# Expert 2's W3 load in two halves: its waits, its semaphore count, and the filler matmuls before the expert loop

A Trainium2 kernel in raw Bass, reviewed for correctness before it was run.

## The reference

~~~python
import jax
import jax.numpy as jnp
from jax import lax
import numpy as np
D_MODEL = 1024
BATCH = 1
SEQ = 512
DEPTH = 1
RWKV_HEADS = 8
RWKV_HEAD = 64
RWKV_WIDTH = RWKV_HEADS * RWKV_HEAD
DECAY_LORA = 64
AAA_LORA = 64
GATE_LORA = 128
RWKV_COLS = 3 * RWKV_WIDTH + DECAY_LORA + AAA_LORA + GATE_LORA
RWKV_SPLITS = [RWKV_WIDTH, 2 * RWKV_WIDTH, 3 * RWKV_WIDTH,
               3 * RWKV_WIDTH + DECAY_LORA, 3 * RWKV_WIDTH + DECAY_LORA + AAA_LORA]
DECAY_SCALE = 0.606531
LN_X_EPS = 64e-5
ATT_HEADS = 8
ATT_HEAD = 64
ATT_WIDTH = ATT_HEADS * ATT_HEAD
ATT_COLS = 3 * ATT_WIDTH
MOBA_BLOCK = 256
MOBA_TOPK = 3
Q_BLOCK = 128
ROPE_THETA = 10000.0
GATE_COLS = 2 * D_MODEL
IN_COLS = RWKV_COLS + ATT_COLS + GATE_COLS
N_GROUPS = 4
EXPERTS_PER_GROUP = 8
N_EXPERTS = N_GROUPS * EXPERTS_PER_GROUP
EXPERT_TOPK = 2
D_EXPERT = D_MODEL // 2
NORM_EPS = 1e-6
NEG_INF = -1e30
kernel_name = 'hybrid_rwkv7_moba_hmoe'
def rms_norm(x, g, eps=NORM_EPS):
    xf = x.astype(jnp.float32)
    y = xf * lax.rsqrt(jnp.mean(xf * xf, axis=-1, keepdims=True) + eps)
    return (y * g.astype(jnp.float32)).astype(x.dtype)
def token_shift(z, mu):
    z_prev = jnp.pad(z, ((0, 0), (1, 0), (0, 0)))[:, :-1]
    return z + (z_prev - z) * mu
def rope(x, positions):
    half = x.shape[-1] // 2
    inv_freq = ROPE_THETA ** (-jnp.arange(half, dtype=jnp.float32) / half)
    ang = positions[:, None] * inv_freq[None, :]
    cos = jnp.cos(ang)[None, :, None, :]
    sin = jnp.sin(ang)[None, :, None, :]
    xf = x.astype(jnp.float32)
    x1, x2 = xf[..., :half], xf[..., half:]
    return jnp.concatenate([x1 * cos - x2 * sin, x2 * cos + x1 * sin], axis=-1).astype(x.dtype)
def rwkv7_time_mix(z, mu_shift, w0, w_lora_up, a0, a_lora_up, g_lora_up,
                   k_k, k_a, r_k, lnx_g, lnx_b):
    f32 = jnp.float32
    out_dtype = z.dtype
    B, S, _ = z.shape
    H, N = RWKV_HEADS, RWKV_HEAD
    z = token_shift(z.astype(f32), mu_shift.astype(f32))
    r, k, v, dw, da, dg = jnp.split(z, RWKV_SPLITS, axis=-1)
    log_w = -DECAY_SCALE * jax.nn.sigmoid(w0.astype(f32) + jnp.tanh(dw) @ w_lora_up.astype(f32))
    a = jax.nn.sigmoid(a0.astype(f32) + da @ a_lora_up.astype(f32))
    g = jax.nn.sigmoid(dg) @ g_lora_up.astype(f32)
    def heads(t):
        return t.reshape(B, S, H, N)
    kk = heads(k * k_k.astype(f32))
    kk = kk / jnp.maximum(jnp.sqrt(jnp.sum(kk * kk, axis=-1, keepdims=True)), 1e-12)
    k = heads(k * (1.0 + (a - 1.0) * k_a.astype(f32)))
    r, v, a, w = heads(r), heads(v), heads(a), heads(jnp.exp(log_w))
    def step(state, inp):
        r_t, w_t, k_t, v_t, a_t, b_t = inp
        sa = jnp.einsum('bhij,bhj->bhi', state, a_t)
        state = (state * w_t[:, :, None, :] + sa[..., None] * b_t[:, :, None, :]
                 + v_t[..., None] * k_t[:, :, None, :])
        y_t = jnp.einsum('bhij,bhj->bhi', state, r_t)
        return state, y_t
    xs = tuple(jnp.moveaxis(t, 1, 0) for t in (r, w, k, v, -kk, kk * a))
    s0 = jnp.zeros((B, H, N, N), f32)
    _, ys = lax.scan(step, s0, xs)
    y = jnp.moveaxis(ys, 0, 1)
    mean = jnp.mean(y, axis=-1, keepdims=True)
    var = jnp.mean(jnp.square(y - mean), axis=-1, keepdims=True)
    yn = ((y - mean) * lax.rsqrt(var + LN_X_EPS)).reshape(B, S, H * N)
    yn = yn * lnx_g.astype(f32) + lnx_b.astype(f32)
    bonus = (jnp.sum(r * k * r_k.astype(f32), axis=-1, keepdims=True) * v).reshape(B, S, H * N)
    return ((yn + bonus) * g).astype(out_dtype)
def moba_attention(z, q_norm_g, k_norm_g):
    f32 = jnp.float32
    B, S, _ = z.shape
    H, hd = ATT_HEADS, ATT_HEAD
    q, k, v = jnp.split(z, 3, axis=-1)
    q = q.reshape(B, S, H, hd)
    k = k.reshape(B, S, H, hd)
    v = v.reshape(B, S, H, hd)
    q = rms_norm(q, q_norm_g)
    k = rms_norm(k, k_norm_g)
    pos = jnp.arange(S, dtype=f32)
    q = rope(q, pos)
    k = rope(k, pos)
    n_blk = -(-S // MOBA_BLOCK)
    s_pad = n_blk * MOBA_BLOCK
    padw = ((0, 0), (0, s_pad - S), (0, 0), (0, 0))
    q = jnp.pad(q, padw).transpose(0, 2, 1, 3)
    k = jnp.pad(k, padw).transpose(0, 2, 1, 3)
    v = jnp.pad(v, padw).transpose(0, 2, 1, 3)
    kb = k.reshape(B, H, n_blk, MOBA_BLOCK, hd)
    vb = v.reshape(B, H, n_blk, MOBA_BLOCK, hd)
    k_mean = jnp.mean(kb.astype(f32), axis=3)
    gate = jnp.einsum('bhsd,bhnd->bhsn', q.astype(f32), k_mean)
    q_blk = jnp.arange(s_pad) // MOBA_BLOCK
    past = jnp.arange(n_blk)[None, :] < q_blk[:, None]
    gate = jnp.where(past, gate, NEG_INF)
    n_sel = min(MOBA_TOPK, n_blk)
    top_val, top_idx = lax.top_k(gate, n_sel)
    top_ok = top_val > 0.5 * NEG_INF
    n_qc = s_pad // Q_BLOCK
    def to_chunks(t):
        t = t.reshape((B, H, n_qc, Q_BLOCK) + t.shape[3:])
        t = jnp.moveaxis(t, 2, 1)
        return t.reshape((B * n_qc, H, Q_BLOCK) + t.shape[4:])
    qc, ic, oc = to_chunks(q), to_chunks(top_idx), to_chunks(top_ok)
    b_ids = jnp.repeat(jnp.arange(B, dtype=jnp.int32), n_qc)
    c_ids = jnp.tile(jnp.arange(n_qc, dtype=jnp.int32), B)
    h_ids = jnp.arange(H)[:, None, None]
    scale = ATT_HEAD ** -0.5
    def attend(args):
        q_c, idx_c, ok_c, b, ci = args
        kbb = kb[b]
        vbb = vb[b]
        k_sel = kbb[h_ids, idx_c]
        v_sel = vbb[h_ids, idx_c]
        s_sel = jnp.einsum('hqd,hqnld->hqnl', q_c, k_sel).astype(f32) * scale
        s_sel = jnp.where(ok_c[..., None], s_sel, NEG_INF).reshape(H, Q_BLOCK, n_sel * MOBA_BLOCK)
        own = (ci * Q_BLOCK) // MOBA_BLOCK
        k_own = lax.dynamic_index_in_dim(kbb, own, axis=1, keepdims=False)
        v_own = lax.dynamic_index_in_dim(vbb, own, axis=1, keepdims=False)
        s_own = jnp.einsum('hqd,hld->hql', q_c, k_own).astype(f32) * scale
        q_pos = ci * Q_BLOCK + jnp.arange(Q_BLOCK)
        k_pos = own * MOBA_BLOCK + jnp.arange(MOBA_BLOCK)
        s_own = jnp.where(k_pos[None, None, :] <= q_pos[None, :, None], s_own, NEG_INF)
        p = jax.nn.softmax(jnp.concatenate([s_sel, s_own], axis=-1), axis=-1).astype(v_own.dtype)
        p_sel = p[..., :n_sel * MOBA_BLOCK].reshape(H, Q_BLOCK, n_sel, MOBA_BLOCK)
        p_own = p[..., n_sel * MOBA_BLOCK:]
        return (jnp.einsum('hqnl,hqnld->hqd', p_sel, v_sel)
                + jnp.einsum('hql,hld->hqd', p_own, v_own))
    out = lax.map(attend, (qc, ic, oc, b_ids, c_ids))
    out = out.reshape(B, n_qc, H, Q_BLOCK, hd).transpose(0, 1, 3, 2, 4).reshape(B, s_pad, H * hd)
    return out[:, :S]
def hierarchical_moe(h, w_rg, b_rg, w_re, b_re, w1, w3, w2):
    f32 = jnp.float32
    B, S, D = h.shape
    T = B * S
    ht = h.reshape(T, D)
    p_group = jax.nn.softmax((ht @ w_rg + b_rg).astype(f32), axis=-1)
    pg_top, g_idx = lax.top_k(p_group, 1)
    e_logits = (ht @ w_re + b_re).astype(f32).reshape(T, N_GROUPS, EXPERTS_PER_GROUP)
    e_logits = jnp.take_along_axis(e_logits, g_idx[:, :, None], axis=1)[:, 0]
    p_exp = jax.nn.softmax(e_logits, axis=-1)
    pe_top, e_idx = lax.top_k(p_exp, EXPERT_TOPK)
    weights = pg_top * pe_top / jnp.sum(pe_top, axis=-1, keepdims=True)
    expert = g_idx * EXPERTS_PER_GROUP + e_idx
    flat = expert.reshape(-1)
    order = jnp.argsort(flat)
    tok = order // EXPERT_TOPK
    sizes = jnp.bincount(flat, length=N_EXPERTS).astype(jnp.int32)
    xs = ht[tok]
    hid = jax.nn.silu(lax.ragged_dot(xs, w1, sizes)) * lax.ragged_dot(xs, w3, sizes)
    ys = lax.ragged_dot(hid, w2, sizes) * weights.reshape(-1)[order][:, None].astype(h.dtype)
    out = jax.ops.segment_sum(ys, tok, num_segments=T)
    return out.reshape(B, S, D)
def setup_inputs(seed: int = 0) -> dict:
    key = jax.random.key(seed)
    ks = jax.random.split(key, 32)
    f32 = jnp.float32
    L = DEPTH
    def nrm(k, shape, scale):
        return jax.random.normal(k, shape, f32) * scale
    def gain(k, shape):
        return 1.0 + 0.05 * jax.random.normal(k, shape, f32)
    return {
        'x': nrm(ks[0], (BATCH, SEQ, D_MODEL), 1.0),
        'c': nrm(ks[1], (BATCH, D_MODEL), 1.0),
        'w_ada': nrm(ks[2], (L, D_MODEL, 6 * D_MODEL), 0.02),
        'b_ada': nrm(ks[3], (L, 6 * D_MODEL), 0.02),
        'ln1_g': gain(ks[4], (L, D_MODEL)),
        'ln2_g': gain(ks[5], (L, D_MODEL)),
        'w_in': nrm(ks[6], (L, D_MODEL, IN_COLS), D_MODEL ** -0.5),
        'mu_shift': jax.random.uniform(ks[7], (L, RWKV_COLS), f32, 0.1, 0.9),
        'w0': jax.random.uniform(ks[8], (L, RWKV_WIDTH), f32, -5.0, 1.0),
        'w_lora_up': nrm(ks[9], (L, DECAY_LORA, RWKV_WIDTH), 0.1),
        'a0': nrm(ks[10], (L, RWKV_WIDTH), 0.5),
        'a_lora_up': nrm(ks[11], (L, AAA_LORA, RWKV_WIDTH), 0.1),
        'g_lora_up': nrm(ks[12], (L, GATE_LORA, RWKV_WIDTH), GATE_LORA ** -0.5),
        'k_k': 0.85 + 0.05 * jax.random.normal(ks[13], (L, RWKV_WIDTH), f32),
        'k_a': gain(ks[14], (L, RWKV_WIDTH)),
        'r_k': nrm(ks[15], (L, RWKV_HEADS, RWKV_HEAD), 0.1),
        'lnx_g': gain(ks[16], (L, RWKV_WIDTH)),
        'lnx_b': nrm(ks[17], (L, RWKV_WIDTH), 0.01),
        'q_norm_g': gain(ks[18], (L, ATT_HEAD)),
        'k_norm_g': gain(ks[19], (L, ATT_HEAD)),
        'w_br_rwkv': nrm(ks[20], (L, RWKV_WIDTH, D_MODEL), RWKV_WIDTH ** -0.5),
        'w_br_moba': nrm(ks[21], (L, ATT_WIDTH, D_MODEL), ATT_WIDTH ** -0.5),
        'w_out': nrm(ks[22], (L, D_MODEL, D_MODEL), D_MODEL ** -0.5),
        'w_rg': nrm(ks[23], (L, D_MODEL, N_GROUPS), D_MODEL ** -0.5),
        'b_rg': nrm(ks[24], (L, N_GROUPS), 0.01),
        'w_re': nrm(ks[25], (L, D_MODEL, N_EXPERTS), D_MODEL ** -0.5),
        'b_re': nrm(ks[26], (L, N_EXPERTS), 0.01),
        'w1': nrm(ks[27], (L, N_EXPERTS, D_MODEL, D_EXPERT), D_MODEL ** -0.5),
        'w3': nrm(ks[28], (L, N_EXPERTS, D_MODEL, D_EXPERT), D_MODEL ** -0.5),
        'w2': nrm(ks[29], (L, N_EXPERTS, D_EXPERT, D_MODEL), D_EXPERT ** -0.5),
    }
def reference(x, c, w_ada, b_ada, ln1_g, ln2_g, w_in, mu_shift, w0, w_lora_up, a0,
              a_lora_up, g_lora_up, k_k, k_a, r_k, lnx_g, lnx_b, q_norm_g, k_norm_g,
              w_br_rwkv, w_br_moba, w_out, w_rg, b_rg, w_re, b_re, w1, w3, w2):
    for l in range(DEPTH):
        mod = jnp.einsum('bd,de->be', jax.nn.silu(c), w_ada[l]) + b_ada[l]
        shift1, scale1, gate1, shift2, scale2, gate2 = jnp.split(mod[:, None, :], 6, axis=-1)
        h = rms_norm(x, ln1_g[l]) * (1.0 + scale1) + shift1
        z = jnp.einsum('bsd,de->bse', h, w_in[l])
        z_rwkv = z[..., :RWKV_COLS]
        z_att = z[..., RWKV_COLS:RWKV_COLS + ATT_COLS]
        z_gate = z[..., RWKV_COLS + ATT_COLS:]
        y_a = rwkv7_time_mix(z_rwkv, mu_shift[l], w0[l], w_lora_up[l], a0[l], a_lora_up[l],
                             g_lora_up[l], k_k[l], k_a[l], r_k[l], lnx_g[l], lnx_b[l])
        y_b = moba_attention(z_att, q_norm_g[l], k_norm_g[l])
        g_a, g_b = jnp.split(jax.nn.sigmoid(z_gate), 2, axis=-1)
        merged = (g_a * jnp.einsum('bsc,cd->bsd', y_a, w_br_rwkv[l])
                  + g_b * jnp.einsum('bsc,cd->bsd', y_b, w_br_moba[l]))
        x = x + gate1 * jnp.einsum('bsd,de->bse', merged, w_out[l])
        h2 = rms_norm(x, ln2_g[l]) * (1.0 + scale2) + shift2
        x = x + gate2 * hierarchical_moe(h2, w_rg[l], b_rg[l], w_re[l], b_re[l], w1[l], w3[l], w2[l])
    return x
_drawn_inputs = setup_inputs
def setup_inputs(seed=0):
    import zlib
    import numpy as np
    out = dict(_drawn_inputs(seed))
    spreads = {}
    factors = {'ln1_g': 3.628,
     'w_lora_up': 3.454,
     'k_k': 35.168,
     'k_a': 3.467,
     'lnx_g': 37.351,
     'lnx_b': 64.0,
     'q_norm_g': 8.0,
     'k_norm_g': 8.0,
     'b_rg': 60.736,
     'b_re': 64.0,
     'ln2_g': 8.0,
     'w_rg': 2.943,
     'w_re': 2.944,
     'w1': 2.732}
    for name, (base, spread) in spreads.items():
        noise = np.random.default_rng([zlib.crc32(name.encode()), seed]).standard_normal(out[name].shape)
        drawn = base * np.exp(spread * noise) if base else spread * noise
        out[name] = jnp.asarray(drawn.astype(out[name].dtype))
    for name, factor in factors.items():
        out[name] = (out[name] * factor).astype(out[name].dtype)
    return out
~~~

## The kernel before

This version passed the check below.

Parts that the change does not touch are left out, as marked.

~~~python
import numpy as np
import concourse.bass as bass
from concourse import mybir
from contextlib import ExitStack
P = 128
SEQ, D = 512, 1024
TT = SEQ // P
KT = D // P
HD = 64
HEADS = 8
W = HEADS * HD
CT = W // P
RW_COLS, ATT_COLS = 3 * W + 256, 3 * W
CH = 64
NCH = SEQ // CH
DECAY = 0.606531
LN_X_EPS, NORM_EPS = 64e-5, 1e-6
NEXP, GROUPS, EPG = 32, 4, 8
DE = D // 2
SLOTS = 64
MAXOV = 15
NPASS = NEXP + MAXOV
NEG = -1e30
BIG_INDEX = 1 << 20
def shape_constants():
# ... lines 26 to 55 left out
    for k, v in parts.items():
        at[k] = (cols, v.shape[1])
        cols += v.shape[1]
    return np.ascontiguousarray(np.concatenate([np.asarray(v, np.float32) for v in parts.values()], 1)), at
CONSTS, CONST_AT = shape_constants()
VECS = [("mu_shift", 14)] + [(n, CT) for n in ("w0", "a0", "k_k", "k_a", "r_k", "lnx_g", "lnx_b")] + [("b_ada", 2 * KT), ("ln1_g", KT), ("c", KT)]
VEC_AT = {n: (sum(k for _, k in VECS[:i]), k) for i, (n, k) in enumerate(VECS)}
VEC_COLS = sum(k for _, k in VECS)
def hybrid_layer(nc, A, out):
    f32, f32r, i32, u32, bf16 = mybir.dt.float32, mybir.dt.float32r, mybir.dt.int32, mybir.dt.uint32, mybir.dt.bfloat16
    ALU, ACT, AX = mybir.AluOpType, mybir.ActivationFunctionType, mybir.AxisListType
    IOA = bass.IndirectOffsetOnAxis
    ctx = ExitStack()
    with ctx:
        def sem(name):
            return ctx.enter_context(nc.semaphore(name))
        def pool_of(stack):
            return lambda name, shape, dt=f32: stack.enter_context(nc.sbuf_tensor(name, shape, dt))
        keep = pool_of(ctx)
        consts = keep("consts", [P, CONSTS.shape[1]])
        NRING = 3
        NADA = 6
# ... lines 78 to 88 left out
        banks = [ctx.enter_context(nc.psum_tensor(f"banks{i}", [P, 2, 512], f32)) for i in range(4)]
        bank = [banks[i // 2][:, i % 2, :] for i in range(8)]
        def const(name, parts=P):
            at, n = CONST_AT[name]
            return consts[0:parts, at:at + n]
        ident = const("ident")
        first = ExitStack()
# ... lines 96 to 114 left out
        ADA_ORDER = [0, 2, 1, 3]
        ada_turn = ADA_ORDER.index
        def ada_acc(n):
            at = ada_turn(n)
            tiles_of = ((2, 2), (2, 3)) if at % 2 == 0 else ((3, 2), (3, 1))
            return [tokm[:, t, i, :, :].rearrange("p a b -> p (a b)") for t, i in tiles_of]
        xp = [ring[:, 2, i, :] for i in range(8)]
        xs = [x[:, i // 2, 512 * (i % 2):512 * (i % 2) + 512] for i in range(8)]
# ... lines 123 to 127 left out
        def group_part(k, at, n, heads=4):
            return flat[:, 3072 * k + at:3072 * k + at + n].rearrange("p (h n) -> p h n", h=heads)
        NG = 4
        FORMS = [flat[:, 3072 * k:3072 * k + 1024].rearrange("p (f h n) -> p f h n", f=4, h=4) for k in range(NG)]
        INV, INVT = ([group_part(k, at, 256) for k in range(NG)] for at in (1024, 1280))
        PP, XX, WU, HH = ([group_part(k, at, n) for k in range(NG)] for at, n in ((1536, 256), (1792, 256), (2048, 512), (2560, 256)))
        GG, QQ = PP, INV
        HH_OF = [flat[:, 6144 * i:6144 * i + 6144].rearrange("p (g n) -> p g n", g=2)[:, :, 2560:2816] for i in range(2)]
        STATE = xs[0].rearrange("p (h n) -> p h n", h=HEADS)
        DECAYS = x[:, 0:3, :].rearrange("p t d -> p (t d)")[:, 512:2560].rearrange("p (s h n) -> p s h n", s=TT, h=HEADS)
# ... lines 138 to 142 left out
        PROB = [flat[:, 4096 + 1024 * b:5120 + 1024 * b].rearrange("p (o n) -> p o n", o=2) for b in range(2)]
        PROBT = [flat[:, 6144 + 1024 * b:7168 + 1024 * b].rearrange("p (o n) -> p o n", o=2) for b in range(2)]
# ... lines 145 to 147 left out
        NUNIT = HEADS // 2 * TT
# ... lines 149 to 154 left out
        NSLOT = 3
# ... lines 156 to 168 left out
        W1_IN = [w_ab[:, :], w_tok[:, 1, :], w_ring[:, 4, :]]
        W3_IN = [w_tok[:, 0, :], w_ring[:, 1, :], w_qkv[:, :]]
        W2_IN = [w_ring[:, 2, :], w_ring[:, 3, :], w_ring[:, 0, :]]
        w13_view = lambda flat: flat.rearrange("p (k n) -> p k n", k=KT)
        w2_view = lambda flat: flat.rearrange("p (k n) -> p k n", k=4)
        h2 = W3_IN[2].rearrange("p (t n) -> p t n", t=TT)
        h2T = (ada_buf[:, 0:4, :], picked[:, :, :].rearrange("p b (a n) -> p (b a) n", n=SEQ))
        ys = mod[0:SLOTS, 2:6, :].rearrange("p (b a) n -> p b (a n)", b=2)
# ... lines 177 to 179 left out
        NR = GROUPS + NEXP
        w_route, b_route = rt[:, 0:KT * NR].rearrange("p (k n) -> p k n", n=NR), rt[:, 288:288 + NR]
        L = rt[:, 324:324 + TT * NR].rearrange("p (t n) -> p t n", n=NR)
# ... lines 183 to 201 left out
        h2_table = nc.dram_tensor("h2_table", [SEQ, D], f32).ap()
        LAST_PAIR, LAST = NEXP // 2 - 1, NEXP - 1
# ... lines 204 to 209 left out
        SCALED_X, TURNED_X, WHOLE_H = TT + 2, 2 * TT + 2, 2 * TT + 2 + KT
# ... lines 211 to 223 left out
        s_late, ssq2, var2, h2_v = (sem(n) for n in (
            "s_late", "ssq2", "var2", "h2_v"))
        h2_stored, h2t_mm, h2t_a, logit_mm, picks_v, rank_mm = (sem(n) for n in (
            "h2_stored", "h2t_mm", "h2t_a", "logit_mm", "picks_v", "rank_mm"))
        exp_in, exp_out, fresh_v, slots_v, slots_mm, gather_v = (sem(n) for n in (
            "exp_in", "exp_out", "fresh_v", "slots_v", "slots_mm", "gather_v"))
        w1_in, w3_in, w2_in = ([sem(f"{n}_in{c}") for c in range(NSLOT)] for n in ("w1", "w3", "w2"))
        rows_in, xt_mm, xt_a = [sem(f"rows_in{b}") for b in range(2)], sem("xt_mm"), sem("xt_a")
        up_mm, silu_done, hid_v, ht_mm, ht_a, w2_mm = (sem(n) for n in (
# ... lines 233 to 240 left out
        past, w2_last, up_quarter = sem("past"), sem("w2_last"), sem("up_quarter")
        w13_turn = lambda e: 16 * (e // NSLOT + 1) + (48 if e % NSLOT == 0 and e else 0)
        s_lora_w, s_act_in = sem("s_lora_w"), sem("s_act_in")
        lora_mm, prep_mm, prep_a = sem("lora_mm"), sem("prep_mm"), sem("prep_a")
# ... lines 245 to 257 left out
        FIRST = [("ada", 0, R1), ("ada", 2, T0), ("z", 0, R0), ("ada", 1, ZR), ("z", 1, QF), ("ada", 3, R2), ("z", 2, R0), ("z", 3, QF), ("att", 0, R1),
                 ("z", 4, R0), ("att", 1, R0), ("att", 2, MF), ("att", 3, R1), ("att", 4, R0), ("att", 5, MF)]
        FREE_FOR = {("z", 1): (first_turned, KT), ("z", 2): (z_mm, 2), ("z", 3): (z_mm, 5), ("att", 0): (ada_in, 2), ("z", 4): (z_mm, 8),
                    ("att", 1): (z_mm, 14), ("att", 3): (att_mm, 2), ("att", 4): (att_mm, 4), ("att", 5): (att_mm, 6)}
        BUF_OF = {(kind, n): v for kind, n, v in FIRST}
        NTH_OF = {(kind, n): sum(w == v for _, _, w in FIRST[:i]) + 1 for i, (kind, n, v) in enumerate(FIRST)}
        Z_N = [256] + [384] * 4
        MIX_AT = {("z", n): KT * sum(Z_N[:n]) for n in range(5)}
# ... lines 266 to 269 left out
        def first_view(kind, n):
            if kind == "ada":
                return flat_of[BUF_OF[kind, n]].rearrange("p (k n) -> p k n", k=KT)
            return flat_of[BUF_OF[kind, n]][:, 0:KT * mix_n(kind, n)].rearrange("p (k n) -> p k n", k=KT)
        def parts_view(kind, n):
            size, buf = KT * mix_n(kind, n), BUF_OF[kind, n]
            lo = part_of[buf][:, 0:size]
            hi = part_of[buf][:, 4096 - 2048:4096] if kind == "att" else part_of[MF][:, 0:size] if buf == R0 else part_of[QF][:, 3072:3072 + size]
            return tuple(f.rearrange("p (k n) -> p k n", k=KT) for f in (hi, lo))
        items = []
        w_gate = A["w_gate"].rearrange("(k p) n -> p k n", p=P)
        N_BEFORE_MERGE = len(items)
# ... lines 282 to 288 left out
        def slot_view(i, k=KT):
            return slot_flat(slot_of[i]).rearrange("p (k n) -> p k n", k=k)
        def slot_flat(v, ring=ring, tokm=tokm):
            return (ring[:, v, :, :].rearrange("p k n -> p (k n)") if v < NRING else
                    tokm[:, (0, 2)[v - NRING]:(2, 4)[v - NRING], :, :, :].rearrange("p t c a b -> p (t c a b)"))
        CUT = [(N_BEFORE_MERGE + i, slot, free) for i, slot, free in ((1, 0, 0), (2, 1, 0), (4, 2, KT), (5, 3, KT), (6, 2, KT + 4), (7, 1, 2 * KT))]
        CUT_H_AT = (9, 11)
        NORM_AT = (1, 3)
        CUT_OF = {c[0]: n for n, c in enumerate(CUT)}
        CUT_AFTER = {0: 1, KT - 2: 2, KT + 1: 3, KT + 5: 4}
        Z_CUTS = 2 * 5 + KT + 2 * 6
# ... lines 300 to 304 left out
        def cut_views(i):
            return tuple(slot_flat(v, ring_r, tokm_r).rearrange("p (k n) -> p k n", k=KT) for v in (CUT[CUT_OF[i]][1], slot_of[i]))
        h_hi, h_lo = x_r[:, :, :], hT_r[:, :, :]
        m_hi, m_lo = hT_r[:, :, :], zr_r[:, 0:KT, :]
# ... lines 309 to 316 left out
        BR_CUT_AT = (4, 6, 8, 10)
        Y_CUT_AT = (12, 13)
        Z_TILES = [12, 13] + [4 * a + ct for ct in range(CT) for a in (1, 0, 2)]
        z_bank = lambda j: bank[(4, 5, 6, 7, 3)[j] if j < 5 else 4 + (j - 5) % 3]
        ADA_LD_AT = [0] * (NADA // 2) + [sum(w == v for _, _, w in FIRST) for v in (ZR, QF, MF)]
        ADA_Q = (22, 38, 54, 64)
        block = ctx.enter_context(nc.Block())
        @block.sync
        def _(sp):
            for t in range(TT):
                sp.dma_start(x[:, t, :], A["x"][P * t:P * t + P, :]).then_inc(s_sum[t], 16)
            for kind, n, buf in FIRST:
                if (kind, n) in FREE_FOR:
                    sp.wait_ge(*FREE_FOR[kind, n])
                src = w_ada[:, :, 512 * n:512 * n + 512]
                if kind != "ada":
                    src = A["w_mix"][:, MIX_AT[kind, n]:MIX_AT[kind, n] + KT * mix_n(kind, n)].rearrange("p (k n) -> p k n", k=KT)
                if (kind, n) == ("ada", 2):
                    sp.dma_start(first_view(kind, n)[:, 0:4, :], src[:, 0:4, :]).then_inc(ring_in[buf], 16)
                    sp.dma_start(first_view(kind, n)[:, 4:KT, :], src[:, 4:KT, :]).then_inc(s_ada2, 16)
                    continue
                sp.dma_start(first_view(kind, n), src).then_inc(ring_in[buf], 16)
                if (kind, n) == ("ada", 3):
                    sp.dma_start(lora_wa[0:64, :], A["w_lora_up"]).then_inc(s_lora_w, 16)
                    sp.dma_start(lora_wa[64:128, :], A["a_lora_up"]).then_inc(s_lora_w, 16)
            sp.wait_ge(h_whole, 2)
            sp.dma_start(lora_g, A["g_lora_up"]).then_inc(s_lora_w, 16)
            def ada_pieces(first, last):
                for q in range(first, last):
                    if q >= NADA:
                        sp.wait_ge(ada_used, q - NADA + 1)
                    n, k = 4 + q // KT, q % KT
                    sp.dma_start(ada_buf[:, q % NADA, :], w_ada[:, k, 512 * n:512 * n + 512]).then_inc(ada_ld[q % NADA], 16)
            for i, (src, _, _) in enumerate(items):
                before = last_in_slot[i]
                if before is not None:
                    sp.wait_ge(items[before][1], items[before][2])
                if i == N_BEFORE_MERGE:
                    sp.wait_ge(gn_mm, 1)
                if i == N_BEFORE_MERGE + 2:
                    sp.wait_ge(gn_done, CT)
                    sp.dma_start(w_route[:, :, 0:GROUPS], A["w_rg"].rearrange("(k p) n -> p k n", p=P)).then_inc(s_late, 16)
                    sp.dma_start(w_route[:, :, GROUPS:NR], A["w_re"].rearrange("(k p) n -> p k n", p=P)).then_inc(s_late, 16)
                    sp.dma_start(b_route[:, 0:GROUPS], A["b_rg"].partition_broadcast(P)).then_inc(s_late, 16)
                    sp.dma_start(b_route[:, GROUPS:NR], A["b_re"].partition_broadcast(P)).then_inc(s_late, 16)
                    sp.wait_ge(pv_out, NUNIT)
                if i in (N_BEFORE_MERGE + 3, N_BEFORE_MERGE + 5):
                    sp.wait_ge(mg_mm, 4 if i == N_BEFORE_MERGE + 3 else KT)
                    if i == N_BEFORE_MERGE + 5:
                        sp.dma_start(ln2_bc, A["ln2_g"].partition_broadcast(P)).then_inc(s_late, 16)
                if i == N_BEFORE_MERGE + 7:
                    sp.wait_ge(mg_mm, 2 * KT)
                    sp.dma_start(x[:, :, :], A["x"].rearrange("(t p) d -> p t d", p=P)).then_inc(s_late, 16)
                k, n = src.shape[1:]
                dst = slot_view(i)[:, 0:k, 0:n] if n <= 512 else slot_view(i, k)
                sp.dma_start(dst, src).then_inc(ring_in[slot_of[i]], 16)
                if i in (2, 4, 5, 6):
                    at = (2, 4, 5, 6).index(i)
                    ada_pieces(ADA_Q[at - 1] if at else 0, ADA_Q[at])
            w1_src, w3_src = (A[n].rearrange("e (p k) n -> e p (k n)", k=KT) for n in ("w1", "w3"))
            w2_src = A["w2"].rearrange("e (p k) n -> e p (k n)", k=4)
            def load_w13(e):
                c = e % NSLOT
                if e == NSLOT:
                    for q in range(4):
                        piece = slice(1024 * q, 1024 * q + 1024)
                        if q < 3:
                            sp.wait_ge(up_quarter, q + 1)
                        else:
                            sp.wait_ge(up_mm, 1)
                        sp.dma_start(W1_IN[c][:, piece], w1_src[e][:, piece]).then_inc(w1_in[c], 16)
                        sp.dma_start(W3_IN[c][:, piece], w3_src[e][:, piece]).then_inc(w3_in[c], 16)
                    return
                if e > NSLOT:
                    sp.wait_ge(up_mm, e - NSLOT + 1)
                sp.dma_start(W1_IN[c], w1_src[e]).then_inc(w1_in[c], 16)
                if e == 1:
                    sp.wait_ge(out_mm, 2 * TT)
                elif e == 2:
                    load_w2(2)
                    for b in range(2):
                        sp.wait_ge(rows_in[b], 16)
                    sp.wait_ge(h2t_mm, KT)
                sp.dma_start(W3_IN[c], w3_src[e]).then_inc(w3_in[c], 16)
            def load_w2(e):
                c = e % NSLOT
                if e == 0:
                    sp.wait_ge(out_mm, TT)
                elif e >= NSLOT:
                    sp.wait_ge(w2_mm, e - NSLOT + 1)
                sp.dma_start(W2_IN[c], w2_src[e]).then_inc(w2_in[c], 16)
            load_w13(0)
            load_w2(0)
            for e in range(1, NEXP):
                load_w13(e)
                if e < LAST - 1 and e != 2:
                    load_w2(e)
                elif e == LAST:
                    load_w2(LAST - 1)
                    sp.wait_ge(w2_mm, LAST - NSLOT + 1)
                    for half, landed in ((slice(0, 2048), w2_in[LAST % NSLOT]), (slice(2048, 4096), w2_last)):
                        sp.dma_start(W2_IN[LAST % NSLOT][:, half], w2_src[LAST][:, half]).then_inc(landed, 16)
            n_over = sp.value_load(passes[0:1, 0:1], min_val=0, max_val=MAXOV)
            with sp.If(n_over > 0):
                with sp.Fori(0, n_over) as j:
                    sp.wait_ge(ov_ready, j + 1)
                    e = sp.value_load(passes[0:1, bass.ds(j + 1, 1)], min_val=0, max_val=NEXP - 1)
                    for dst, src, landed in ((W1_IN[0], w1_src, ov_in), (W3_IN[0], w3_src, ov_in), (W2_IN[0], w2_src, ov_in)):
                        sp.dma_start(dst, src[bass.ds(e, 1)].rearrange("e p n -> (e p) n")).then_inc(landed, 16)
            for n in range(2):
                for t in range(TT):
                    sp.wait_ge(s_final, TT * n + t + 1)
                    sp.dma_start(out[P * t:P * t + P, 512 * n:512 * n + 512], x[:, t, 512 * n:512 * n + 512]).then_inc(s_done, 16)
            sp.wait_ge(s_done, 16 * 2 * TT)
        def ring_wait(eng, i):
            eng.wait_ge(ring_in[slot_of[i]], 16 * nth_in_slot[i])
        LEVELS = ["p1", "nm1", "p2", "nm2", "p3", "nm3", "p4", "nm4", "p5", "m5"]
        MM_EVENTS = ["ab", "t0", "x"] + LEVELS + ["wu", "gh", "q"]
        V_EVENTS = ["me", "mo", "tt", "n0", "m0", "p1", "p2", "p3", "p4", "p5", "g", "q"]
        A_EVENTS = ["x", "nm1", "nm2", "nm3", "nm4", "m5", "wu", "h"]
        mm_at = lambda half, e: len(MM_EVENTS) * half + MM_EVENTS.index(e) + 1
        v_at = lambda half, e: len(V_EVENTS) * half + V_EVENTS.index(e) + 1
        a_at = lambda half, e: len(A_EVENTS) * half + A_EVENTS.index(e) + 1
        def weight_of(e):
            return row_weight[:, e:e + 1] if isinstance(e, int) else row_weight[:, bass.ds(e, 1)]
        def turned(b):
            return bank[b][:, :].rearrange("p (k n) -> p k n", k=KT)
        @block.scalar
        def _(act):
            act.dma_start(cols[:, 0:VEC_COLS], A["vecs"]).then_inc(s_vecs, 16)
            act.dma_start(ident, A["consts"][:, 0:P]).then_inc(s_ident, 16)
            act.wait_ge(s_vecs, 16)
            act.activation(small[:, 8:8 + KT], c_col, ACT.Silu).then_inc(first_act, 1)
            for t in range(TT):
                act.wait_ge(s_sum[t], 16)
                act.activation(x_n[:, t, :], x[:, t, :], ACT.Square,
                               accum_out=small[:, 16 + t:17 + t]).then_inc(first_act, 1)
            act.wait_ge(first_dve, 1)
            act.activation(small[:, 28:32], small[:, 20:24], ACT.Sqrt).then_inc(first_act, 1)
            act.wait_ge(first_dve, 2)
            for t in range(TT):
                act.activation(x_n[:, t, :], x[:, t, :], ACT.Copy, scale=small[:, 24 + t:25 + t]).then_inc(first_act, 1)
            act.dma_start(consts[:, P:], A["consts"][:, P:]).then_inc(s_const, 16)
            for k in range(KT):
                act.wait_ge(first_turned, k + 1)
                act.activation(hT[:, k, :], bank[2 + k % 2][:, :], ACT.Copy).then_inc(first_act, 1)
            def cut_hi(dst, src):
                act.activation(dst, src, ACT.Copy).then_inc(cut_a, 1)
            def cut_first(kind, n, half):
                if half == 0:
                    land(act, kind, n)
                ks = slice(4 * half, 4 * half + 4)
                cut_hi(parts_view(kind, n)[0][:, ks, :], first_view(kind, n)[:, ks, :])
            cut_first("z", 0, 0)
            cut_first("z", 0, 1)
            act.wait_ge(first_act, TURNED_X + KT)
            def modulated(k):
                act.activation(hT[:, k, :], hT[:, k, :], ACT.Identity, scale=scale1[:, k:k + 1], bias=shift1[:, k:k + 1]).then_inc(first_act, 1)
            def cut_h(k):
                act.wait_ge(first_act, WHOLE_H + k + 1)
                cut_hi(h_hi[:, k, :], hT[:, k, :])
            for half in range(2):
                act.wait_ge(first_dve, 2 + half + 1)
# ... lines 480 to 713 left out
            def turned_h2(t):
                for n in range(2):
                    act.wait_ge(h2t_mm, 2 * t + n + 1)
                    act.activation(h2T[n][:, :, P * t:P * t + P], bank[2 + n][:, :].rearrange("p (k n) -> p k n", k=4), ACT.Copy).then_inc(h2t_a, 1)
                act.dma_start(h2_table[P * t:P * t + P, :], h2[:, t, :]).then_inc(h2_stored, 16)
# ... lines 719 to 840 left out
        def _(dve):
# ... lines 842 to 996 left out
            def bc4(name):
                return const(name).unsqueeze(1).to_broadcast([P, 4, CH])
            def f4(ap):
                return ap.rearrange("p (h n) -> p h n", h=4)
            causal = const("causal2").rearrange("p (i n) -> p i n", i=2).unsqueeze(2).to_broadcast([P, 2, 4, CH])
            def masked_forms(half, k):
# ... lines 1003 to 1177 left out
            def of_token(i):
                return stats[i].unsqueeze(2).to_broadcast([P, TT, NEXP])
            def const4(name, n=NEXP):
                return const(name)[:, 0:n].unsqueeze(1).to_broadcast([P, TT, n])
            def pick(dst, values, top, cand, n):
                t4 = stats[top].unsqueeze(2).to_broadcast([P, TT, n])
# ... lines 1184 to 1191 left out
            LG = L[:, :, 0:GROUPS]
# ... lines 1193 to 1245 left out
            NS = SEQ // SLOTS - 1
            def of_starts(ap, n):
                return ap.unsqueeze(2).to_broadcast([P, n, NS]), starts.unsqueeze(1).to_broadcast([P, n, NS])
            seq(dve.tensor_copy(counts, bank[7][:, 0:NEXP]))
            seq(dve.tensor_tensor(steps, *of_starts(counts, NEXP), ALU.is_gt))
# ... lines 1251 to 1349 left out
        def _(pe):
# ... lines 1351 to 1374 left out
            def three_passes(dst, a, b, k, col_a, col_b, nk=KT):
                for n, (i, l) in enumerate(((0, 0), (0, 1), (1, 0))):
                    mm = pe.matmul(dst, a[i][:, k, col_a], b[l][:, k, col_b], start=(k == 0 and n == 0), stop=(k == nk - 1 and n == 2))
                return mm
            def z_part(j, ks):
                item = 0 if j < 2 else 1 + (j - 2) // 3
                at = P * (j if j < 2 else (j - 2) % 3)
                for k in ks:
                    if j == 0:
                        pe.wait_ge(cut_v, h_cut_count(k) + 1)
                    mm = three_passes(z_bank(j)[:, :], parts_view("z", item), (h_hi, h_lo), k, slice(at, at + P), slice(0, SEQ))
                return mm
            def lora(ct):
                for i, rows in enumerate((slice(0, 64), slice(64, 128))):
# ... lines 1389 to 1477 left out
            def head_of(k, i):
                h = 4 * (k % 2) + i
                return h // 2, h % 2
            def forms(half, k):
                if half:
# ... lines 1483 to 1686 left out
                    pe.wait_ge(gn_done, CT + 2)
                for k in range(KT):
                    mm = three_passes(bank[2 + j % 2][:, :], cut_views(i), (h_hi, h_lo), k,
                                      slice(P * (ct % 4), P * (ct % 4) + P), slice(0, SEQ))
                mm.then_inc(mg_mm, 1)
            def ada_rows(n):
                pe.wait_ge(ada_used, KT * (n - 3))
                if n >= 8:
                    pe.wait_ge(ada_out, n - 7)
                pe.matmul(bank[4 + n % 4][:, :], one.to_broadcast([P, P]), mod[:, n - 4, :], start=True, stop=True).then_inc(ada_mm, 1)
            for b in range(2):
                project(KT * b)
                project(KT * b + 1)
                for ct in range(KT):
                    if ct >= 2:
                        project(KT * b + ct)
                    gate(KT * b + ct)
                    if ct % 2 and KT * b + ct > 1:
                        ada_rows(3 + (KT * b + ct) // 2)
            ada_rows(11)
            pe.wait_ge(pv_out, NUNIT)
            def turn_h2(t):
                for n in range(2):
                    pe.wait_ge(h2_v, 2 * t + n + 1)
                    if t:
                        pe.wait_ge(h2t_a, 2 * t - 1 + n)
                    for k in range(4 * n, 4 * n + 4):
                        mm = pe.transpose(bank[2 + n][:, P * (k % 4):P * (k % 4) + P], h2[:, t, k * P:k * P + P], ident)
                    mm.then_inc(h2t_mm, 1)
            thrice = bank[0][:, 0:3 * TT * NR].rearrange("p (t c n) -> p t c n", t=TT, c=3)
            def run_dense(n):
                for _ in range(n):
                    pe.matmul(bank[5][:, :].rearrange("p (a n) -> p a n", a=4), ident, ident.unsqueeze(1).to_broadcast([P, 4, P]), start=True, stop=True)
            def logits(t):
                for k in range(KT):
                    if k % 4 == 0:
                        pe.wait_ge(h2t_a, 2 * t + k // 4 + 1)
                    mm = pe.matmul(thrice[:, t, :, :], h2T[k // 4][:, k % 4, P * t:P * t + P], w_route[:, k, :].unsqueeze(1).to_broadcast([P, 3, NR]),
                                   start=(k == 0), stop=(k == KT - 1))
                return mm
            for j in range(2 * TT):
                i = len(items) - 2 + j // TT
                if j == TT:
                    pe.wait_ge(cut_v, lo_count(5) + 2)
                if j >= TT:
                    pe.wait_ge(x2_done, j - TT + 1)
                else:
                    pe.wait_ge(ada_out, 5 + j)
                for k in range(KT):
                    if j == 0:
                        pe.wait_ge(cut_v, lo_count(4) + 2 + k + 1)
                    mm = three_passes(bank[4 + j % TT][:, :], (m_hi, m_lo), cut_views(i), k,
                                      slice(P * (j % TT), P * (j % TT) + P), slice(0, 512))
                mm.then_inc(out_mm, 1)
                if j == 2 * TT - 2:
                    turn_h2(0)
            pe.wait_ge(s_late, 96)
            turn_h2(1)
            logits(0)
            run_dense(1)
            turn_h2(2)
            logits(1)
            logits(2)
            turn_h2(3)
            logits(3).then_inc(logit_mm, 1)
            run_dense(9)
            pe.wait_ge(picks_v, 1)
            later = bank[1][:, NEXP:TT * NEXP]
            pe.matmul(bank[1][:, 0:NEXP], const("before"), PICKS[:, 0, :], start=True, stop=True)
            pe.matmul(later, const("before"), PICKS[:, 1:TT, :], start=True, stop=False)
            pe.matmul(later, ones, picked_to[:, 0:TT - 1, :], start=False, stop=True)
            mm = pe.matmul(bank[7][:, 0:NEXP], ones, picked_to[:, TT - 1, :], start=True, stop=True)
            mm.then_inc(rank_mm, 1)
            run_dense(2)
            def fill_table(dst, of):
                for j in range(2 * TT):
                    mm = pe.matmul(dst, slot_hot[:, j, :], of[:, j, :], start=(j == 0), stop=(j == 2 * TT - 1))
                mm.then_inc(slots_mm, 1)
            pe.wait_ge(slots_v, 1)
            fill_table(bank[4][0:SLOTS, 0:2 * NEXP], values.rearrange("p j c n -> p j (c n)"))
            run_dense(5)
            def turn_rows(b):
                for k in range(KT):
                    mm = pe.transpose(turned(b)[:, k, :], picked[0:SLOTS, b, k:D:KT], ident[0:SLOTS, 0:SLOTS])
                return mm
            def up(c, b, quarters=False):
                w1, w3 = w13_view(W1_IN[c]), w13_view(W3_IN[c])
                for k in range(KT):
                    pe.matmul(bank[2][0:SLOTS, :], xT[:, b, k, :], w1[:, k, :], start=(k == 0), stop=(k == KT - 1))
                    mm = pe.matmul(bank[3][SLOTS:P, :], xT[:, b, k, :], w3[:, k, :], start=(k == 0), stop=(k == KT - 1))
                    if quarters and k in (1, 3, 5):
                        mm.then_inc(up_quarter, 1)
                return mm
            def turn_hid():
                for k in range(4):
                    mm = pe.transpose(bank[4][:, SLOTS * k:SLOTS * k + SLOTS], hid[:, k:DE:4], ident[0:SLOTS, 0:SLOTS])
                return mm
            def down(c, ks=range(4)):
                w2 = w2_view(W2_IN[c])
                for k in ks:
                    for n in range(2):
                        mm = pe.matmul(bank[5][SLOTS * n:SLOTS * n + SLOTS, :], hidT[:, k, :], w2[:, k, 512 * n:512 * n + 512], start=(k == 0), stop=(k == 3))
                return mm
            def do_rows(e):
                pe.wait_ge(rows_in[e % 2], 16 * (e // 2 + 1))
                if e >= 2:
                    pe.wait_ge(xt_a, e - 1)
                turn_rows(e % 2).then_inc(xt_mm, 1)
            def row_products(e, first):
                p = e // 2 - 1
                for i in range(4 * (e % 2) + first, 4 * (e % 2) + first + 2):
                    q, t, n = 8 * p + i, i // 2, i % 2
                    if i == 0:
                        pe.wait_ge(hot_v, p + 1)
                        pe.wait_ge(rows_cut_v, 2 * p + 2)
                    if q >= 2:
                        pe.wait_ge(prod_v, q - 1)
                    onto = pair_hot[p % 2][:, P * t:P * t + P]
                    pe.matmul(bank[6 + q % 2][:, :], onto, rows_hi[:, 512 * n:512 * n + 512], start=True, stop=False)
                    pe.matmul(bank[6 + q % 2][:, :], onto, rows_lo[:, 512 * n:512 * n + 512], start=False, stop=True).then_inc(prod_mm, 1)
            def first_products(e):
                c = e % NSLOT
                pe.wait_ge(xt_a, e + 1)
                pe.wait_ge(w1_in[c], w13_turn(e))
                pe.wait_ge(w3_in[c], w13_turn(e))
                if e:
                    pe.wait_ge(hid_v, e)
                up(c, e % 2, e == 0).then_inc(up_mm, 1)
            def hidden_turned(e):
                pe.wait_ge(hid_v, e + 1)
                turn_hid().then_inc(ht_mm, 1)
            def second_product(e):
                c, turn = e % NSLOT, 16 * (e // NSLOT + 1)
                pe.wait_ge(ht_a, e + 1)
                pe.wait_ge(w2_in[c], turn)
                if e:
                    pe.wait_ge(y_v, 2 * e)
                if e == LAST:
                    down(c, range(0, 2))
                    pe.wait_ge(w2_last, 16)
                down(c, range(2, 4) if e == LAST else range(4)).then_inc(w2_mm, 1)
            do_rows(0)
            for e in range(LAST - 1):
                first_products(e)
                if e == 0:
                    pe.wait_ge(slots_v, 2)
                    fill_table(bank[7][0:SLOTS, 0:2 * MAXOV], values.rearrange("p j c n -> p (j c n)")[:, 0:2 * TT * 2 * MAXOV].rearrange("p (j n) -> p j n", j=2 * TT))
                do_rows(e + 1)
                if e >= 2:
                    row_products(e, 0)
                hidden_turned(e)
                if e >= 2:
                    row_products(e, 2)
                second_product(e)
            first_products(LAST - 1)
            do_rows(LAST)
            row_products(LAST - 1, 0)
            hidden_turned(LAST - 1)
            row_products(LAST - 1, 2)
            first_products(LAST)
            row_products(LAST, 0)
            second_product(LAST - 1)
            hidden_turned(LAST)
            row_products(LAST, 2)
            second_product(LAST)
            n_over = pe.value_load(passes[0:1, 0:1], min_val=0, max_val=MAXOV)
            with pe.If(n_over > 0):
                with pe.Fori(0, n_over) as j:
                    pe.wait_ge(ov_rows, 16 * j + 16)
                    pe.sem_inc(past, 1)
                    turn_rows(0).then_inc(ov_xt, 1)
                    pe.wait_ge(ov_xe, j + 1)
                    pe.wait_ge(ov_in, 48 * j + 48)
                    up(0, 0).then_inc(ov_mm, 1)
                    pe.wait_ge(ov_hid, j + 1)
                    pe.sem_inc(past, 1)
                    turn_hid().then_inc(ov_ht, 1)
                    pe.wait_ge(ov_hte, j + 1)
                    down(0).then_inc(ov_y, 1)
                    pe.wait_ge(ov_ys, 2 * j + 2)
                    pe.sem_inc(past, 1)
                    for i in range(2 * TT):
                        mm = pe.matmul(bank[i][:, :], token_hot_over[:, P * (i // 2):P * (i // 2) + P], ys[:, 1, 512 * (i % 2):512 * (i % 2) + 512],
                                       start=True, stop=True)
                    mm.then_inc(ov_out, 1)
                    pe.wait_ge(ov_ready, j + 2)
                    pe.sem_inc(past, 1)
            pe.wait_ge(hot_v, LAST_PAIR + 1)
            pe.wait_ge(prod_v, 8 * LAST_PAIR)
            onto = pair_hot[LAST_PAIR % 2].bitcast(f32)
            for n in range(2):
                pe.wait_ge(y_v, 2 * NEXP - 1 + n)
                for t in range(TT):
                    pe.matmul(bank[TT * n + t][:, :], onto[:, P * t:P * t + P], pair_rows[:, 512 * n:512 * n + 512], start=True, stop=True).then_inc(last_mm, 1)
_INS = ["x", "w_ada", "b_ada", "ln2_g", "w_lora_up", "a_lora_up", "g_lora_up", "q_norm_g", "k_norm_g", "w_br_rwkv", "w_br_moba",
        "w_out", "w_rg", "b_rg", "w_re", "b_re", "w1", "w3", "w2"]
def kernel(**inputs):
    import numpy as _np
    import concourse.bacc as _bacc
    from concourse import mybir as _mybir
    from concourse.bass_utils import run_bass_kernel_spmd as _run
    nc = _bacc.Bacc("TRN2", target_bir_lowering=False, num_devices=1, dynamic_dma_scratch_size=4096)
    arrays, A = {}, {}
    for name in _INS:
        a = _np.ascontiguousarray(inputs[name])
        a = a.reshape(a.shape[1:])
        arrays[f"in_{name}"] = a
        A[name] = nc.dram_tensor(f"in_{name}", a.shape, _mybir.dt.from_np(a.dtype), kind="ExternalInput").ap()
    arrays["in_vecs"] = _np.ascontiguousarray(_np.concatenate(
        [_np.asarray(inputs[n]).reshape(-1)[:k * P].reshape(k, P).T for n, k in VECS], axis=1))
    A["vecs"] = nc.dram_tensor("in_vecs", (P, VEC_COLS), _mybir.dt.float32, kind="ExternalInput").ap()
# ... lines 1898 to 1902 left out
    for name in ("w_mix", "w_gate"):
        A[name] = nc.dram_tensor(f"in_{name}", arrays[f"in_{name}"].shape, _mybir.dt.float32, kind="ExternalInput").ap()
    arrays["in_consts"] = CONSTS
    A["consts"] = nc.dram_tensor("in_consts", CONSTS.shape, _mybir.dt.float32, kind="ExternalInput").ap()
    out = nc.dram_tensor("out", (SEQ, D), _mybir.dt.float32, kind="ExternalOutput").ap()
    hybrid_layer(nc, A, out)
    r = _run(nc, [arrays], core_ids=[0])
    return r.results[0]["out"].reshape(1, SEQ, D)
~~~

## The change

The weight load for the third expert's W3 lands in the buffer that held h2, and until now it started only after both row gathers had arrived. The change splits it: the first 2048 columns are fetched as soon as the PE has transposed all of h2, and the second 2048 follow the gathers, so part of the transfer overlaps the routing work. Since slot 2 of `w3_in` now receives one extra increment of 16, `first_products` adds 16 to its target when `c == 2`. Two more filler matmuls keep the PE busy while the routing finishes.

~~~diff
--- before.py
+++ after.py
@@ -393,11 +393,14 @@
                 if e == 1:
                     sp.wait_ge(out_mm, 2 * TT)
                 elif e == 2:
                     load_w2(2)
+                    sp.wait_ge(h2t_mm, KT)
+                    sp.dma_start(W3_IN[c][:, 0:2048], w3_src[e][:, 0:2048]).then_inc(w3_in[c], 16)
                     for b in range(2):
                         sp.wait_ge(rows_in[b], 16)
-                    sp.wait_ge(h2t_mm, KT)
+                    sp.dma_start(W3_IN[c][:, 2048:4096], w3_src[e][:, 2048:4096]).then_inc(w3_in[c], 16)
+                    return
                 sp.dma_start(W3_IN[c], w3_src[e]).then_inc(w3_in[c], 16)
             def load_w2(e):
                 c = e % NSLOT
                 if e == 0:
@@ -1763,9 +1766,9 @@
                     mm = pe.matmul(dst, slot_hot[:, j, :], of[:, j, :], start=(j == 0), stop=(j == 2 * TT - 1))
                 mm.then_inc(slots_mm, 1)
             pe.wait_ge(slots_v, 1)
             fill_table(bank[4][0:SLOTS, 0:2 * NEXP], values.rearrange("p j c n -> p j (c n)"))
-            run_dense(5)
+            run_dense(7)
             def turn_rows(b):
                 for k in range(KT):
                     mm = pe.transpose(turned(b)[:, k, :], picked[0:SLOTS, b, k:D:KT], ident[0:SLOTS, 0:SLOTS])
                 return mm
@@ -1807,9 +1810,9 @@
             def first_products(e):
                 c = e % NSLOT
                 pe.wait_ge(xt_a, e + 1)
                 pe.wait_ge(w1_in[c], w13_turn(e))
-                pe.wait_ge(w3_in[c], w13_turn(e))
+                pe.wait_ge(w3_in[c], w13_turn(e) + (16 if c == 2 else 0))
                 if e:
                     pe.wait_ge(hid_v, e)
                 up(c, e % 2, e == 0).then_inc(up_mm, 1)
             def hidden_turned(e):
~~~

## The check

The check is the build for the chip, then a run in the instruction-level simulator with its race detector on. The run must end, and the outputs must be finite and agree with the reference within bounds. The ways it can end:

A. it passes
B. a data race: two accesses to the same memory (SBUF, PSUM or DRAM) that nothing orders, a PSUM bank conflict among them
C. a semaphore race: a wait that different increments can meet, or an increment or clear that is not ordered with a wait and can change what the wait sees
D. deadlock or hang: instructions wait on each other for ever, whether the build finds the cycle, the simulator stops, or the run times out
E. NaN or inf turns up in an output or on the way
F. wrong values: finite, but they differ from the reference by more than the check allows
G. a read of memory that was never written or still holds another tile's data, or an access out of bounds
H. the build refuses the kernel: no space, an operand or instruction that the hardware rules do not allow, or a check of the builder such as low-precision accumulation
I. the chip stops the program with an error

## The review, before the run

**Reuse of `W3_IN[2]`, the highest risk.** `h2 = W3_IN[2].rearrange("p (t n) -> p t n", t=TT)` makes the destination the same bytes as h2. Each h2 tile is 1024 columns, so `W3_IN[c][:, 0:2048]` is h2 tiles 0 and 1, and `2048:4096` is tiles 2 and 3.

h2 has two visible kinds of reader. The PE transposes it in `turn_h2`. The ACT queue also copies each tile to DRAM with `act.dma_start(h2_table[P * t:P * t + P, :], h2[:, t, :]).then_inc(h2_stored, 16)`.

- PE reads: `h2t_mm` gets 2 increments per tile, 8 in all. `sp.wait_ge(h2t_mm, KT)` waits for 8, so every transpose is finished. DVE's writes precede them through `h2_v`. This side is safe.
- DMA reads: these complete only on `h2_stored`, and SP never waits on that in the code shown. The old order covered them indirectly. A gather can presumably start only after `h2_stored`, so `rows_in[b] >= 16` implied that the stores had finished reading. The first half is now issued before that wait.

Does `h2t_mm >= 8` imply that stores 0 and 1 are complete? `turn_h2(3)` waits for `h2t_a` up to 2*3-1+1 = 6. That means ACT finished its copies for tile 2, and so had already issued stores 0 and 1. Issue is not completion. The store follows the copies in `turned_h2`, and the copies' increments carry nothing about the transfer. The wait on `s_late` concerns other loads. No shown chain PE → SP passes through `h2_stored`.

The Trainium skill, "DMA: Bandwidth & Descriptors", says only the full completion increment shows a transfer is done, and that nothing orders DMAs across engines. The ACT-queue read of `h2[:, 0:2, :]` and the SP-queue write of `W3_IN[2][:, 0:2048]` are therefore unordered. If the write won, `h2_table` would receive weight values and the gathers would hand them to the experts. In practice the stores are probably finished, but a race detector needs an ordering edge. Only a wait on `h2_stored` in hidden code ahead of the last `h2_v` or `h2t_a` increments could supply one, and nothing there would need it.

The second half still follows both `rows_in` waits and `h2t_mm`. It is as safe as before.

**`w3_in[2]` counts.** Expert 2 adds 32, and the wait is 16*1 + 16 = 32, which needs both halves. Expert 5 brings the total to 48 and waits for 32 + 16 = 48. Expert 29 waits for 160 + 16 = 176, and 32 + 9*16 = 176. Later loads in the slot wait for `up_mm`, so no early increment can stand in. Slots 0 and 1 are unchanged; expert 3 still waits for 32 + 48 = 80.

**Control flow.** The new `return` skips the old full load, so W3 is not loaded twice. `load_w2(2)` is still called inside, and the outer loop still excludes `e == 2`.

**Deadlock.** SP waits for the same events in another order. The transposes precede the routing and gathers and need no W3 data, so no cycle is added.

**Shapes.** Both slices are 128 × 2048 on source and destination, dtype unchanged, and together they cover all 4096 columns.

**`run_dense(7)`.** The two extra matmuls are start/stop writes to `bank[5]`, where five already ran at this point. They precede the first `down`, on the same engine, and no semaphore counts them.

**Numerics.** The arithmetic is unchanged if the buffers hold the intended data.

**Least trust:** the first-half `dma_start` after `sp.wait_ge(h2t_mm, KT)`, with no wait that covers the h2 stores of tiles 0 and 1. The repair is to wait for their completion first: for all four stores on `h2_stored`, or on a separate semaphore for tiles 0 and 1. A wait for 32 on the shared one could be met by a mix of four stores in flight.

A 0.18, B 0.74, C 0.03, D 0.01, E 0.005, F 0.02, G 0.01, H 0.004, I 0.001

Forecast: B.

## The result

The version failed with a data race.

~~~text
RaceCondition: Single-core race (core 0)
WRITE(w_qkv) without proper synchronization with prior op READ(w_qkv) that updates h2_stored to 16, but this WRITE only waited on h2_stored >= 0. Both are SDMA packets (numbered per (queue, engine) ring, over the whole run, in the order their producers registered them): prior is packets on HWDGE queue of Activation (qActDynamicHW) engines 0,1,2,3,4,5,6,7,8,9,10,11,12,13,14,15 (#3 on engine 0); current is packets on HWDGE queue of SP (qSPDynamicHW) engines 0,1,2,3,4,5,6,7,8,9,10,11,12,13,14,15 (#109 on engine 0): different DMA queues, and nothing but a waited semaphore orders packets across que [cut]
Prior Instruction I-1200 : ACT DMACopy out=[dt.float32@h2_table_set:[[1024, 128], [1, 1024]]] in=[dt.float32@w_qkv_set:[[4096, 128], [1, 1024]]] queue=qActDynamicHW mode=Copy oob_is_err=True cce_op=AluOpType.bypass single_packet=False ant_dge_precooked=True  update:S[h2_stored]+=16
Current Instruction I-241 :  SP DMACopy wait:S[h2t_mm]>=8 out=[dt.float32@w_qkv_set:[[4096, 128], [1, 2048]]] in=[dt.float32@in_w3_set+1048576:[[4096, 128], [1, 2048]]] queue=qSPDynamicHW mode=Copy oob_is_err=True cce_op=AluOpType.bypass single_packet=False ant_dge_precooked=True  update:S[w3_in2]+=16
~~~

## The repair

A later version passed the same check. Against the failing version:

~~~diff
--- before.py
+++ after.py
@@ -389,18 +389,19 @@
                     return
                 if e > NSLOT:
                     sp.wait_ge(up_mm, e - NSLOT + 1)
                 sp.dma_start(W1_IN[c], w1_src[e]).then_inc(w1_in[c], 16)
                 if e == 1:
                     sp.wait_ge(out_mm, 2 * TT)
                 elif e == 2:
                     load_w2(2)
                     sp.wait_ge(h2t_mm, KT)
+                    sp.wait_ge(h2_stored, 16 * TT)
                     sp.dma_start(W3_IN[c][:, 0:2048], w3_src[e][:, 0:2048]).then_inc(w3_in[c], 16)
                     for b in range(2):
                         sp.wait_ge(rows_in[b], 16)
                     sp.dma_start(W3_IN[c][:, 2048:4096], w3_src[e][:, 2048:4096]).then_inc(w3_in[c], 16)
                     return
                 sp.dma_start(W3_IN[c], w3_src[e]).then_inc(w3_in[c], 16)
             def load_w2(e):
                 c = e % NSLOT
                 if e == 0:
~~~

## Why

`h2` and `W3_IN[2]` are one buffer. `W3_IN` lists `w_qkv[:, :]` as its third entry, and `h2 = W3_IN[2].rearrange("p (t n) -> p t n", t=TT)` splits it into four tiles of 1024 columns. The new first-half load writes columns 0 to 2047, which are tiles 0 and 1.

In the code shown, each tile has two late readers. The PE transposes it, and the ACT queue copies it out with `act.dma_start(h2_table[P * t:P * t + P, :], h2[:, t, :]).then_inc(h2_stored, 16)`. The failing version waits only for the first reader: `sp.wait_ge(h2t_mm, KT)` counts transposes, two increments per tile, eight in all. It says nothing of the ACT queue's transfer.

The tool's two instructions match this.
- The prior one is an ACT copy from `w_qkv_set` to `h2_table_set`, with no offset on either side. It brings `h2_stored` to 16, so it is the store of tile 0.
- The current one is an SP copy that carries `wait:S[h2t_mm]>=8`, reads `in_w3_set+1048576` and is 128 by 2048. One expert's W3 is 1024 × 512 = 524288 elements, so the offset is expert 2, and the width is the new first half.
- "only waited on h2_stored >= 0" means that no chain of waits reaching this write passes through `h2_stored`.

`h2t_a` does not close the gap. `turned_h2` raises it on the copies out of PSUM and then issues the store, so it shows at most that earlier stores were issued.

The version before passed because its whole load also stood behind `sp.wait_ge(rows_in[b], 16)`. The natural reading is that the gathers read `h2_table` after waiting for `h2_stored`, so their arrival covered the stores. The gather code is left out, so that link is inferred. The change moved half the load ahead of that wait and put nothing in its place.

The repair adds `sp.wait_ge(h2_stored, 16 * TT)` before the first half. Four stores add 16 each, so 64 can be reached only when all four have completed. The read of every tile is then over before SP issues the write. This is a real cure, not a way to quiet the checker, because the missing order now exists on the machine's own completion signal. It is the only line that differs, and the later version passed.

The split itself, the extra 16 in `first_products` for `c == 2` and `run_dense(7)` stand unchanged in the passing version, so none of them fails the check by itself; the split did harm because it moved a write ahead of the wait that had covered the stores.

The message names only the store of tile 0. By the code, the store of tile 1 was equally unordered against the same write, but the report shows one pair. The runs do not show whether the overlap the change sought survives the wait for all four stores, nor whether the second half still needs its `rows_in` waits now.

## On a chip

The fault is real on a chip, though whether it strikes depends on timing that no run shows: if the W3 write passed an unfinished store, `h2_table` would take weight values and gathers that read it would feed them to experts. This rests on the code and on the Trainium skill's "DMA: Bandwidth & Descriptors", which states that nothing orders transfers across the SDMA engines and that only the full completion count shows a transfer is done. No chip run is shown.

## The review in hindsight

The forecast and the cause were both right. The deciding step was to list every reader of `h2`, the ACT store as well as the PE transposes, and then to ask whether `h2t_mm >= 8` implies that the stores are complete. Counting `h2t_a` up to 6 and noting "Issue is not completion" settled it, and the first of the two repairs the review proposed, a wait for all four stores on `h2_stored`, is the one that passed.

One flaw is small: "In practice the stores are probably finished" rests on no timing that the code gives. The remark that a wait for 32 could be met by a mix of four stores in flight is sound, and the repair's wait for 64 avoids it.

## What to carry to other kernels

When a load is moved earlier or split, list every reader of the bytes it overwrites, including outgoing DMAs, and find the wait that covers each one. A wait that is removed from a load's path may have been covering a reader it does not name, as `rows_in` seems to have done here for the stores of `h2`. A semaphore raised by a compute engine does not by itself show that a DMA reading the same buffer has finished; look for a chain of waits that goes back to that DMA's own completion. If several DMAs in flight together share the semaphore, wait for their full total.
